# A change to a kernel

A Trainium2 kernel in raw Bass. Each change is traced through the code before it is run; then its result is given, and at the end why.

## The inputs

From the reference program:

~~~python
D_MODEL = 1024
BATCH = 1
SEQ = 256
DEPTH = 2
HEAD_DIM = 64
MOBA_HEADS = 8
MOBA_BLOCK = 256
MOBA_TOPK = 3
SB_HEADS = 8
MLA_HEADS = 8
MLA_Q_LORA = 256
MLA_KV_LORA = 128
MLA_NOPE = 64
MLA_ROPE = 32
MLA_V = 64
MLA_QK = MLA_NOPE + MLA_ROPE
ROPE_THETA = 500000.0
PARTIAL_ROT = HEAD_DIM // 4
Q_BLOCK = 128
D_FF = 2816
N_BRANCH = 3
BRANCH_W = 512
N_SUB = 3
EPS = 1e-6
MOBA_W = MOBA_HEADS * HEAD_DIM
SB_W = SB_HEADS * HEAD_DIM
SPLIT_1 = 3 * MOBA_W
SPLIT_2 = SPLIT_1 + 3 * SB_W
SPLIT_3 = SPLIT_2 + MLA_Q_LORA
SPLIT_4 = SPLIT_3 + MLA_KV_LORA
SPLIT_5 = SPLIT_4 + MLA_ROPE
N_IN = SPLIT_5 + N_BRANCH * D_MODEL
ROPE_THETA_2 = 10000.0
NORM_EPS = 1e-6
BIG = 1e9
NSA_HEADS = 8
NSA_KV_GROUPS = 2
NSA_HEADS_PER_GROUP = NSA_HEADS // NSA_KV_GROUPS
CMP_BLOCK = 32
CMP_STRIDE = 16
CMP_HIDDEN = 256
SLC_BLOCK = 64
SLC_TOPK = 16
WINDOW = 512
NSA_WIDTH = NSA_HEADS * HEAD_DIM
NSA_KV_WIDTH = NSA_KV_GROUPS * HEAD_DIM
DIFF_HEADS = 4
DIFF_QK_WIDTH = DIFF_HEADS * 2 * HEAD_DIM
def setup_inputs(seed=0):
    out = dict(first_inputs(seed))
    for name, value in second_inputs(seed + 1).items():
        if name != "x":
            out[name + "_2"] = value
    return out
def setup_inputs(seed=0):
    import zlib
    import numpy as np
    out = dict(_drawn_inputs(seed))
    spreads = {}
    factors = {'mla_q_norm': 4.281,
     'cmp_pos_k_2': 25.289,
     'cmp_k_w2_2': 2.675,
     'cmp_pos_v_2': 5.178,
     'diff_lq1_2': 4.712,
     'diff_lk1_2': 8.0,
     'diff_lq2_2': 3.483,
     'diff_lk2_2': 8.0,
     'diff_subln_2': 4.208,
     'sgu_norm_2': 8.0,
     'b_merge_2': 8.0,
     'sgu_b_2': 3.443,
     'ffn_norm_2': 2.92}
    for name, (base, spread) in spreads.items():
        noise = np.random.default_rng([zlib.crc32(name.encode()), seed]).standard_normal(out[name].shape)
        drawn = base * np.exp(spread * noise) if base else spread * noise
        out[name] = __import__('jax').numpy.asarray(drawn.astype(out[name].dtype))
    for name, factor in factors.items():
        out[name] = (out[name] * factor).astype(out[name].dtype)
    return out
~~~

## The kernel

This version passes the check below. Parts that the changes do not touch are left out, as marked.

~~~python
import math
from collections import Counter
from contextlib import ExitStack, contextmanager
import numpy as np
import concourse.bass as bass
from concourse import mybir
F32 = mybir.dt.float32
F32R = mybir.dt.float32r
I32 = mybir.dt.int32
ALU = mybir.AluOpType
ACT = mybir.ActivationFunctionType
AX = mybir.AxisListType
P = 128
S = 256
D = 1024
KD = D // P
DEPTH = 2
FF = 2816
HD = 64
HEADS = 8
NJ = FF // 256
TW = 2048
RING = 3
EPS = 1e-6
NEG = -1e30
MLA_NOPE, MLA_ROPE = 64, 32
MLA_QK = MLA_NOPE + MLA_ROPE
C_CMP, N_CMP = 32, (S - 32) // 16 + 1
G = 2
FFN_TILES = 3 * NJ
MIX1_TILES = 39
MIX2_TILES = 42
B1_TILES = 2 * FFN_TILES + MIX1_TILES
B2_TILES = MIX2_TILES + FFN_TILES
N_TILES = DEPTH * (B1_TILES + B2_TILES)
ADA_PER_SUB = 24
ADA_UNITS = DEPTH * 3 * ADA_PER_SUB
CONSTS = {}
_at = 0
for _name, _w in [("ident", 128), ("inv1024", 128), ("negmask", 256), ("cmask", 30), ("cmask01", 30),
                  ("invf", 1), ("rsign", 1), ("eps", 1), ("lam_init", 4)]:
    CONSTS[_name] = (_at, _at + _w)
    _at += _w
N_CONST = _at
N_MATRICES = CONSTS["invf"][0]
BLOCK1 = {}
_at = 0
for _name, _w in [("neg_lower", 128), ("neg_ones", 128),
                  ("inv256", 128), ("inv128", 128), ("negmask_sb", 384)]:
    BLOCK1[_name] = (_at, _at + _w)
    _at += _w
N_BLOCK1 = _at
BLOCK2 = {}
_at = 0
for _name, _w in [("inv128", 128), ("b_merge", 24), ("subln", 1), ("sgu_norm", 4),
                  ("lvec", 256), ("sgu_b", 512), ("sgu_wT", 512), ("w2k", 256), ("w2v", 128), ("pos", 32)]:
    BLOCK2[_name] = (_at, _at + _w)
    _at += _w
N_BLOCK2 = _at
PAR1 = {}
_at = 0
for _name, _w in [("ada_b", 72), ("norm_pre", 24), ("norm_post", 24), ("b_gate", 24), ("q_norm", 2), ("kv_norm", 1)]:
    PAR1[_name] = (_at, _at + _w)
# ... lines 64 to 70 stand in the diff
    37, "g_chunks": 22, "gates": 12, "gt_ready": 2, "gu_free": 22, "gb_ready": 22, "ga_ready": 22, "ub_ready": 22, "ua_ready": 22, "h_ready": 27, "hh_ready": 3, "hi_ready":
    105, "kr_ready": 1, "l_ready": 8, "lo_ready": 105, "m_free": 6, "merges": 6, "mh_ready": 2, "ml_ready": 2,
    "o_ready": 24, "p_ready": 16, "pairs": 12, "part_ready": 8, "pj_out": 37, "pt_ready": 16, "r_ready": 8,
    "raw_full0": 35, "raw_full1": 35, "raw_full2": 35, "rope_done": 9, "rot_in0": 1, "rot_in1": 1, "rot_in2": 1, "rot_in3": 1,
    "rot_kr": 1, "rot_mla0": 1, "rot_mla1": 1, "rot_mla2": 1, "rot_mla3": 1, "rstd_ready": 1,
    "s_ready": 16, "sil_ready": 22, "sm_ready": 16, "sp_ready": 8, "sq_ready": 2, "stat_ready": 1,
    "bank_done": 8, "t2_ready": 27, "t_ready": 16, "tile_used": 105, "w_ready": 8, "x_ready": 9, "y_ready":
    12, "yhi_ready": 12, "z_ready": 8, "zm_ready": 8,
    "bsq_ready": 12,
    "ga_rms": 3,
    "gb_rms": 3,
    "x_rms": 6,
    "xsq_ready": 3,
    "u_ready": 9,
    "u1_ready": 3,
    "tr_ready": 12,
    "gcol_ready": 3,
    "grow_out": 3,
    "mods_ready": 3}
LAYER2 = {
    "a_ready": 11, "aux_out": 5, "aux_ready": 5, "cl_ready": 1, "cp_ready": 1, "cs_ready": 1, "ct_out": 1,
    "ct_ready": 2, "cx_ready": 1, "e_ready": 24, "fills": 32, "g_chunks": 11, "gates": 12, "gh_pre": 1,
    "gh_ready": 1, "gl_ready": 1, "gu_free": 11, "gb_ready": 11, "ga_ready": 11, "ub_ready": 11, "ua_ready": 11, "h_ready": 16, "hi_ready": 75, "hx_ready": 2,
    "lam_exp": 1, "lam_pre": 1, "lo_ready": 75, "m_free": 6, "merges": 6, "mh_ready": 2, "mix_done": 1,
    "ml_ready": 2, "o_ready": 20, "odt_ready": 4, "oh_ready": 4, "ol_ready": 1, "p_ready": 20, "pairs": 8,
    "part_ready": 2, "pj_out": 32, "pt_ready": 20, "raw_full0": 25, "raw_full1": 25, "raw_full2": 25,
    "rope_done": 8, "rot_in0": 2, "rot_in1": 2, "rot_in2": 2, "rot_in3": 2, "rstd_ready": 2, "s_ready": 24, "sg_ready": 1, "sil_ready": 11,
    "sm_ready": 24, "sq_ready": 2, "stat_ready": 2, "bank_done": 5, "t2_ready": 16, "t_ready": 20,
    "tile_used": 75, "ug_ready": 1, "vq_ready": 1, "vr_ready": 1, "vs_ready": 1, "vsum_ready": 1, "wt_ready":
    1, "x_ready": 6, "xb32_ready": 2, "xb_ready": 2, "y_ready": 8, "yhi_ready": 4,
    "xsq_ready": 2,
    "x_rms": 4,
    "u_ready": 6,
    "u1_ready": 2,
    "tr_ready": 8,
    "mods_ready": 1}
FFN_BODY = {"a_ready": 2, "g_chunks": 2, "gu_free": 2, "gb_ready": 2, "ga_ready": 2, "ub_ready": 2, "ua_ready": 2, "hi_ready": 6, "lo_ready": 6, "raw_full0": 2, "raw_full1": 2,
            "raw_full2": 2, "sil_ready": 2, "tile_used": 6}
ADA_BESIDE_1 = {"ada_used": 6, "ada_full0": 3, "ada_full1": 3}
ADA_BESIDE_2 = {"ada_used": 4, "ada_full0": 2, "ada_full1": 2}
class Tally:
    def __init__(self, eng, sems):
        self.eng, self.sems, self.n, self.loops = eng, sems, Counter(), []
    def value(self, name, n):
        v = n * UNIT.get(name, 1)
        for turn, per in self.loops:
            if per.get(name):
                v = turn * (per[name] * UNIT.get(name, 1)) + v
        return v
    def counts(self, name):
        self.n[name] += 1
        return self.sems[name], UNIT.get(name, 1)
    def next(self, name, k=1):
        self.n[name] += k
        return self.sems[name], self.value(name, self.n[name])
    def nth(self, name, n):
        assert n >= 1, (name, n)
        return self.sems[name], self.value(name, n)
    @contextmanager
    def loop(self, count, per):
        before = Counter(self.n)
        with self.eng.Fori(0, count) as turn:
            self.loops.append((turn, per))
            yield turn
            self.loops.pop()
        for name in set(self.n) | set(per):
            made = self.n[name] - before[name]
            assert made in (0, per.get(name, 0)), (name, made)
            if made or not self.loops:
                self.n[name] = before[name] + per.get(name, 0) * count
def build(nc, w, ada, xin, cin, posin, const_in, block1_in, par1_in, block2_in, norms2_in, final_in, out):
    ctx = ExitStack()
    with ctx:
        def sb(name, shape, dt=F32):
            return ctx.enter_context(nc.sbuf_tensor(name, [P] + list(shape), dt))
        raw = sb("raw", [RING, TW])
        whi = sb("whi", [RING, TW], F32R)
        wlo = sb("wlo", [RING, TW], F32R)
        x = sb("x", [2, D])
        hx = sb("hx", [2, KD, S], F32R)
# ... lines 151 to 158 left out
        merged = sb("merged", [KD, S])
        set_a = sb("set_a", [20, S])
# ... lines 161 to 164 left out
        rstd = sb("rstd", [2, S])
# ... lines 166 to 181 left out
        nmax = sb("nmax", [2, 2])
        esum = sb("esum", [2, 2])
        rsum = sb("rsum", [2, 2])
        gts = sb("gts", [2, 24])
        kcT = sb("kcT", [30])
        vcm = sb("vcm", [2, HD])
        cml = sb("cml", [3, 16])
        lam = sb("lam", [8])
        gate_b = sb("gate_b", [24])
        idle = sb("idle", [384], F32R)
        spare = sb("spare", [1])
        ps = ctx.enter_context(nc.psum_tensor("ps", [P, 8, 512], F32))
        def c(name, rows=P):
            a, b = CONSTS[name]
            return const[0:rows, a:b]
        def c1(name):
            a, b = BLOCK1[name]
            return blk[:, a:b]
        def c2(name):
            a, b = BLOCK2[name]
            return blk[:, a:b]
        def p1(name, i=0, n=None):
            a, b = PAR1[name]
            return par1[:, a + i:a + i + n] if n else par1[:, a:b]
        sq = set_a[:, 0:8, :]
        res = set_a[:, 0:8, :].rearrange("p (t c) s -> p t (c s)", t=2)
        unit_x = set_a[:, 8:16, :].rearrange("p (t c) s -> p t (c s)", t=2)
        g_row = set_b[:, 4:8, :].rearrange("p c s -> p (c s)")
        h32 = merged
        HI_BY_SCALAR = 5
        H_BANK = (6, 7, 0, 1)
        ACROSS = ((0, 0), (1, 0), (0, 1), (1, 1))
        ALONG = ((0, 0), (0, 1), (1, 0), (1, 1))
        final_row = adat[:, 0, :]
        ident = c("ident")
        stat = ps[:, 6, :].rearrange("p (c s) -> p c s", c=2)
        names = ["raw_full0", "raw_full1", "raw_full2", "hi_ready", "lo_ready", "tile_used",
                 "ada_full0", "ada_full1", "ada_used", "c_ready", "block1_over", "gt_ready", "first_used",
                 "x_ready", "sq_ready", "bank_done", "bsq_ready", "ga_rms", "gb_rms", "xsq_ready", "x_rms", "u_ready", "u1_ready", "tr_ready",
                 "gcol_ready", "grow_out", "mods_ready", "stat_ready", "t2_ready", "hh_ready", "h_ready",
                 "sil_ready", "gu_free", "a_ready", "gb_ready", "ga_ready", "ub_ready", "ua_ready",
                 "pj_out", "rope_done", "rot_in0", "rot_in1", "rot_in2", "rot_in3", "rot_kr",
                 "rot_mla0", "rot_mla1", "rot_mla2", "rot_mla3",
                 "s_ready", "sm_ready", "e_ready", "p_ready", "t_ready", "pt_ready", "o_ready",
                 "yhi_ready", "y_ready",
                 "z_ready", "zm_ready", "l_ready", "sp_ready", "r_ready", "arg_ready", "w_ready",
                 "kr_ready", "m_free", "mh_ready", "ml_ready",
                 "aux_ready", "aux_out", "xb_ready", "cl_ready", "cs_ready", "cx_ready", "cp_ready",
                 "ct_ready", "ct_out", "rstd_ready", "vsum_ready", "ug_ready", "vr_ready", "oh_ready", "ol_ready",
                 "vs_ready", "sg_ready", "gh_pre", "gh_ready", "gl_ready", "lam_pre", "lam_exp",
                 "ang_ready", "tab_ready", "mix_done", "part_ready",
                 "xb32_ready", "hx_ready", "vq_ready", "odt_ready", "wt_ready"]
        sems = {n: ctx.enter_context(nc.semaphore(n)) for n in names}
        s_load = ctx.enter_context(nc.semaphore("s_load"))
        s_x = ctx.enter_context(nc.semaphore("s_x"))
        s_first = [ctx.enter_context(nc.semaphore(f"s_first{i}")) for i in range(16)]
        s_c = ctx.enter_context(nc.semaphore("s_c"))
        s_idle = ctx.enter_context(nc.semaphore("s_idle"))
        s_const = ctx.enter_context(nc.semaphore("s_const"))
        s_pos = ctx.enter_context(nc.semaphore("s_pos"))
        s_blk1 = ctx.enter_context(nc.semaphore("s_blk1"))
        s_blk2 = ctx.enter_context(nc.semaphore("s_blk2"))
        s_fnorm = ctx.enter_context(nc.semaphore("s_fnorm"))
        s_final = ctx.enter_context(nc.semaphore("s_final"))
        s_out = ctx.enter_context(nc.semaphore("s_out"))
        block = ctx.enter_context(nc.Block())
        def q_moba(h, lo, hi):
            return set_a[64 * (h % 2):64 * (h % 2) + 64, h // 2, lo:hi]
        def k_moba(h, lo, hi):
            return set_a[64 * (h % 2):64 * (h % 2) + 64, 4 + h // 2, lo:hi]
        va = set_a[:, 8:12, :].rearrange("p (t c) s -> p t (c s)", t=2)
        vb = set_b[:, 8:12, :].rearrange("p (t c) s -> p t (c s)", t=2)
        vm = set_a[:, 16:20, :].rearrange("p (t c) s -> p t (c s)", t=2)
        def q_sb(h, lo, hi):
            return set_b[64 * (h % 2):64 * (h % 2) + 64, h // 2, lo:hi]
        def k_sb(h, lo, hi):
            return set_b[64 * (h % 2):64 * (h % 2) + 64, 4 + h // 2, lo:hi]
        def q_mla(h, lo, hi):
            return set_a[0:MLA_QK, h, lo:hi]
        def k_mla(h, lo, hi):
# ... lines 262 to 267 stand in the diff
        cq_raw = set_a[:, 12:15, :]
        kr = merged[64:96, 7, :]
        gs = ff[:, :, :]
        a32 = ff[:, 2:4, :]
        last_gates = set_b[:, 0:4, :]
        gate_sum = set_b[:, 0:2, :]
        up_sum = set_b[:, 2:4, :]
        x2 = set_a[:, 16:20, :].rearrange("p (i g) s -> p i g s", i=2)
        v_slc = set_a[:, 12:14, :]
        v_win = set_a[:, 14:16, :]
        def nsa_head(u):
            return 2 * (u // 4) + u % 2
        def nsa_branch(u):
            return u % 4 // 2
        def q_nsa(u, lo, hi):
            h = nsa_head(u)
            return set_a[64 * (h % 2):64 * (h % 2) + 64, 4 + h // 2, lo:hi]
        def k_nsa(u, lo, hi):
            h = nsa_head(u)
            return set_a[64 * (h % 2):64 * (h % 2) + 64, 8 + 2 * nsa_branch(u) + h // 4, lo:hi]
        pcT = merged[0:N_CMP, :, :].rearrange("p a (b t) -> p (a b) t", b=2)
        od = set_a[:, 8:12, :]
        odt = set_a[:, 12:16, :]
        sq_od = set_a[:, 16:20, :]
        u_act = set_a[:, 0:4, :]
        vg = set_a[:, 4:8, :].rearrange("p (t c) s -> p t (c s)", t=2)
        hid = [bufC[0:32, i, 0:256] for i in range(2)]
        gT = bufC[0:32, 1, 0:256]
        xb32 = [t[:, :, :].rearrange("p a b -> p (a b)")[:, 0:480] for t in (bufA, bufB)]
        xhi = [smallhi[:, :], yhi[:, 1, :, :].rearrange("p a s -> p (a s)")]
        xlo = [smalllo[:, :], ylo[:, 1, :, :].rearrange("p a s -> p (a s)")]
        hidT = [bufA[:, 1, 128 + 64 * i:192 + 64 * i].rearrange("p (a b) -> p a b", a=2)[:, :, 0:30] for i in range(2)]
        early = adat[:, :, :].rearrange("p a (c s) -> p (a c) s", s=S)
        late = cact[:, :].rearrange("p (c s) -> p c s", s=S)
        def gates_at(n, half):
            return early[:, 4 * half:4 * half + 4, :] if n == 1 else late if (n, half) == (2, 1) else gs
        cmpl = bufB[:, 0, 0:240]
        first_ada = [raw[:, 1 + i // 2, (i % 2) * D:(i % 2 + 1) * D] for i in range(4)]
        first_ada += [t.rearrange("p a s -> p (a s)") for t in
                      (set_b[:, 0:4, :], set_b[:, 4:8, :], set_b[:, 8:12, :], set_a[:, 16:20, :],
                       merged[:, 0:4, :], merged[:, 4:8, :], ff[:, :, :])]
        first_ada += [adat[:, 0, :], adat[:, 1, :]]
        first_ada += [first_ada[2], first_ada[3], first_ada[4]]
        class Instance:
            def __init__(self, q, k, units, scale, turns, values, pair_units, rows, double_turn, fused=False,
                         halves=True):
                self.q, self.k, self.units, self.scale = q, k, units, scale
                self.turns, self.values, self.pair_units = turns, values, pair_units
                self.rows, self.double_turn, self.fused = rows, double_turn, fused
                self.halves = halves
        def head_values(v, h, kb):
            return v[:, kb, HD * h:HD * h + HD]
        moba = Instance(q_moba, k_moba, 8, HD ** -0.5, 8, lambda u, kb: head_values(va, u, kb), 2,
                        lambda u: (64 * (u % 2), 64 * (u % 2) + 64), True)
        mla = Instance(q_mla, k_mla, 8, MLA_QK ** -0.5, 8, lambda u, kb: head_values(vm, u, kb), 2,
                       lambda u: (64 * (u % 2), 64 * (u % 2) + 64), False, halves=False)
        stick = Instance(q_sb, k_sb, 8, 1.0, 0, lambda u, kb: head_values(vb, u, kb), 2,
                         lambda u: (64 * (u % 2), 64 * (u % 2) + 64), False)
        nsa = Instance(q_nsa, k_nsa, 16, HD ** -0.5, 16,
                       lambda u, kb: (v_slc, v_win)[nsa_branch(u)][:, kb, 128 + HD * (u // 8):128 + HD * (u // 8) + HD], 4,
                       lambda u: (64 * (u % 2), 64 * (u % 2) + 64), True)
        diff = Instance(q_sb, k_sb, 8, HD ** -0.5, 4, lambda u, kb: vb[:, kb, 128 * u:128 * u + 128], 1,
                        lambda u: (0, 128), False, fused=True)
        @block.sync
        def _(sp):
            sp.dma_start(cact[:, :], cin.partition_broadcast(P)).then_inc(s_c, 16)
            for i in (0, 3):
                sp.dma_start(first_ada[i], ada[i]).then_inc(s_first[i], 16)
            sp.dma_start(raw[:, 0, :], w[0]).then_inc(sems["raw_full0"], 16)
            for i in (6, 9, 12):
                sp.dma_start(first_ada[i], ada[i]).then_inc(s_first[i], 16)
            for i in (13, 14, 15):
                sp.wait_ge(sems["first_used"], i - 10)
                sp.dma_start(first_ada[i], ada[i]).then_inc(s_first[i], 16)
            for j, used in ((1, 2), (2, 15)):
                sp.wait_ge(sems["first_used"], used)
                sp.dma_start(raw[:, j, :], w[j]).then_inc(sems[f"raw_full{j}"], 16)
            T = Tally(sp, sems)
            def load(at, j):
                sp.dma_start(raw[:, j, :], w[bass.ds(at, 1), :, :].rearrange("a p n -> p (a n)"))\
                    .then_inc(sems[f"raw_full{j}"], 16)
            def load_ffn(first):
                with sp.Fori(0, NJ) as turn:
                    for j in range(RING):
                        sp.wait_ge(sems["lo_ready"], first + turn * RING + j + 1)
                        load(first + turn * RING + (RING + j), j)
            def load_mixer(first, tiles, beside):
                for k in range(tiles):
                    sp.wait_ge(sems["lo_ready"], first + k + 1)
                    load(first + (k + RING), k % RING)
                    beside(k)
            def exchange(dst, src, heads, half, ready):
                for head in heads:
                    for a, b in ((head, head + half), (head + half, head)):
                        sp.dma_start(dst[a:a + half], src[b:b + half]).then_inc(sems[ready], 16)
            def taken(n):
                sp.wait_ge(*T.nth("pj_out", T.n["pj_out"] + n))
            def beside_block1(k):
                if 1 <= k <= 4:
                    i = k - 1
                    taken(1 + i)
                    exchange(rot_k[i], set_a[:, 2 * i:2 * i + 2, :], (0, HD), HD // 8, f"rot_in{i}")
                elif k == 15:
                    taken(15)
                    exchange(rot_kr, kr, (0,), MLA_ROPE // 2, "rot_kr")
                elif k in (17, 18):
# ... lines 374 to 379 stand in the diff
                    taken(1 + i)
                    exchange(set_a[:, 4 + 2 * i:6 + 2 * i, :], set_a[:, 2 * i:2 * i + 2, :], (0, HD), HD // 2, f"rot_in{i}")
                elif k in (4, 5):
                    i = k - 4
                    taken(4 + 2 * i)
                    exchange(rot_k[i], set_a[:, 8 + 2 * i:10 + 2 * i, :], (0, HD), HD // 2, f"rot_in{2 + i}")
                elif k in (9, 12, 13, 14):
                    i = (9, 12, 13, 14).index(k)
                    taken((9, 12, 13, 14)[i])
                    sp.wait_ge(*T.nth("rope_done", T.n["rope_done"] + (4, 4, 4, 5)[i]))
                    exchange(rot_sb[i], set_b[:, 2 * i:2 * i + 2, :], (0, HD), HD // 2, f"rot_in{i}")
            with T.loop(DEPTH, LAYER1) as layer:
                load_ffn(layer * B1_TILES)
                load_mixer(layer * B1_TILES + FFN_TILES, MIX1_TILES, beside_block1)
                load_ffn(layer * B1_TILES + (FFN_TILES + MIX1_TILES))
            with T.loop(DEPTH - 1, LAYER2) as layer:
                load_mixer(layer * B2_TILES + DEPTH * B1_TILES, MIX2_TILES, beside_block2)
                load_ffn(layer * B2_TILES + (DEPTH * B1_TILES + MIX2_TILES))
            at = DEPTH * B1_TILES + (DEPTH - 1) * B2_TILES
            load_mixer(at, MIX2_TILES, beside_block2)
            with sp.Fori(0, NJ - 1) as turn:
                for j in range(RING):
                    sp.wait_ge(sems["lo_ready"], turn * RING + (at + MIX2_TILES + j + 1))
                    load(turn * RING + (at + MIX2_TILES + RING + j), j)
            for i in range(4):
                t, at = i // 2, slice(i % 2 * 512, i % 2 * 512 + 512)
                sp.wait_ge(s_final, i + 1)
                sp.dma_start(out[:, t, at], res[:, t, at]).then_inc(s_out, 16)
            sp.wait_ge(s_out, 64)
        @block.tensor
        def _(pe):
            T = Tally(pe, sems)
            mm = nc.tensor.matmul
            free6 = [None]
            fresh_h = [False]
            def blocks(out_ap, pairs, start=True, stop=True, skip=False):
                last = None
                for i, (sh, sl, mh, ml) in enumerate(pairs):
                    first, end = i == 0, i == len(pairs) - 1
                    mm(out_ap, sh, mh, start=start and first, stop=False, skip_group_check=skip)
                    mm(out_ap, sh, ml, start=False, stop=False, skip_group_check=skip)
                    last = mm(out_ap, sl, mh, start=False, stop=stop and end, skip_group_check=skip)
                return last
            def tile():
                slot = T.n["lo_ready"] % RING
                pe.wait_ge(*T.next("lo_ready"))
                return slot
            def wait_bank6():
                if free6[0]:
                    pe.wait_ge(*T.nth(*free6[0]))
            def open_fill():
                k = T.n["fills"]
                T.n["fills"] += 1
                if k >= 2:
                    pe.wait_ge(*T.nth("pj_out", k - 1))
                return 4 + k % 2
            def features(bank, slot, width=256, chunks=2):
                if fresh_h[0]:
                    for k in range(KD):
                        pe.wait_ge(*T.next("h_ready"))
                        for i in range(chunks):
                            col = k * width + i * P
                            last = blocks(ps[:, bank, i * S:(i + 1) * S],
                                          [(whi[:, slot, col:col + P], wlo[:, slot, col:col + P],
                                            hhi[:, k, :], hlo[:, k, :])],
                                          start=(k == 0 and i == 0), stop=(k == KD - 1), skip=True)
                    fresh_h[0] = False
                    return last
                for i in range(chunks):
                    last = chunk(bank, slot, i, width)
                return last
            def chunk(bank, slot, i, width=256):
                return blocks(ps[:, bank, i * S:(i + 1) * S],
                              [(whi[:, slot, k * width + i * P:k * width + (i + 1) * P],
                                wlo[:, slot, k * width + i * P:k * width + (i + 1) * P],
                                hhi[:, k, :], hlo[:, k, :]) for k in range(KD)])
            def features_around(between):
                slot = tile()
                bank = open_fill()
                chunk(bank, slot, 0)
# ... lines 460 to 486 left out
            def gate_row(i):
                pe.wait_ge(*T.next("gcol_ready"))
                for m in range(KD):
                    last = nc.tensor.transpose(ps[:, 4 + m // 4, m % 4 * P:(m % 4 + 1) * P],
                                               modf[:, i, 16 + m:17 + m].broadcast_to([P, P]), ident)
# ... lines 492 to 494 left out
            def wait_ropes(n):
                pe.wait_ge(*T.next("rope_done", n))
# ... lines 497 to 552 left out
            def attend(ins, beside, before=lambda u: None, first_turn=lambda: None):
                for s in range(ins.units - 2):
                    if s < ins.units:
                        if not ins.halves:
                            scores(ins, (s,))
                        elif s % 2 == 0:
# ... lines 559 to 572 left out
            def sticks(beside):
                for s in range(HEADS + 3):
                    if s < HEADS and s % 2 == 0:
# ... lines 576 to 587 left out
                    if 1 <= s < HEADS:
# ... lines 589 to 602 left out
            def merge_branch(n, bank=6, between=lambda: None):
# ... lines 604 to 608 left out
                elif k >= 1:
# ... lines 610 to 697 left out
            with T.loop(DEPTH, LAYER1):
# ... lines 699 to 722 left out
                def beside_sticks(s):
# ... lines 724 to 738 left out
                    elif s in (1, 3, 6, 7):
                        merge_gate()
                    elif s == 2:
# ... lines 742 to 753 left out
                    elif s == 4:
# ... lines 755 to 771 left out
                    elif s == 5:
                        merge_branch(0)
                    elif s == 8:
# ... lines 775 to 778 left out
                pe.wait_ge(*T.next("kr_ready"))
# ... lines 780 to 803 left out
            with T.loop(DEPTH, LAYER2) as layer:
# ... lines 805 to 859 left out
                for h in range(HEADS):
# ... lines 861 to 870 left out
                for h in range(HEADS):
# ... lines 872 to 879 left out
                def beside_nsa(s):
                    if s in (1, 3):
                        project("tokens")
                    elif s in (5, 7):
                        project("features")
                    elif s in (9, 11, 13):
# ... lines 886 to 905 left out
                def beside_diff(s):
# ... lines 907 to 910 left out
                    elif s in (3, 4):
                        merge_gate()
                    elif s == 5:
# ... lines 914 to 951 left out
        def _(act):
            T = Tally(act, sems)
# ... lines 954 to 986 left out
            def root(n=1, bank=6):
                act.wait_ge(*T.next("stat_ready"))
                A(rstd[:, 0:n, :], ps[:, bank, 0:n * S].rearrange("p (c s) -> p c s", c=n), ACT.Ln, bias=c("eps"))
                act.drain()
                A(rstd[:, 0:n, :], rstd[:, 0:n, :], ACT.Exp, scale=-0.5).then_inc(*T.counts("rstd_ready"))
# ... lines 992 to 1084 left out
            def sticks(n, beside, earlier=0):
                r0, o0 = T.n["r_ready"], T.n["o_ready"] + earlier
                for s in range(HEADS + 3):
                    if s < HEADS:
                        split_ahead()
                    if 2 <= s <= HEADS + 1:
# ... lines 1091 to 1095 left out
                    if s >= HEADS:
# ... lines 1097 to 1100 left out
                    if s < HEADS:
# ... lines 1102 to 1114 left out
                T.n["r_ready"] += HEADS
# ... lines 1116 to 1210 left out
            with T.loop(DEPTH, LAYER1) as layer:
                sublayer_begin(modf[:, 0, 8:16], modf[:, 0, 0:8])
                with act.If(layer < 1):
                    act.wait_ge(sems["raw_full1"], 16)
                    A(whi[:, 1, :], raw[:, 1, :], ACT.Copy).then_inc(sems["hi_ready"], 1)
# ... lines 1216 to 1243 left out
                def beside_sticks(s):
                    if s == 0:
# ... lines 1246 to 1248 left out
                        A(kr, ps[64:96, 4 + T.n["pj_out"] % 2, 0:S], ACT.Copy).then_inc(*T.counts("pj_out"))
# ... lines 1250 to 1253 left out
                    elif s in (1, 3, 5, 6, 7, 8):
                        merge_step({1: 0, 3: 1, 5: 2, 6: 0, 7: 1, 8: 2}[s], 0, s // 6, True)
                    elif s == 2:
# ... lines 1257 to 1262 left out
                    elif s == 4:
# ... lines 1264 to 1294 left out
            with T.loop(DEPTH, LAYER2) as layer:
# ... lines 1296 to 1353 left out
                def beside_nsa(s):
# ... lines 1355 to 1357 left out
                    elif s in (5, 7):
                        tile_done()
                        take(u_act[:, s - 5:s - 3, :])
                    elif s in (9, 11, 13):
# ... lines 1362 to 1372 left out
                def beside_diff(s):
# ... lines 1374 to 1378 left out
                    elif s in (3, 4):
                        gate_into(gs, 0, 0, s - 3, 0)
                    elif s == 5:
# ... lines 1382 to 1434 left out
        def _(v):
            T = Tally(v, sems)
            tt, ts, stt = nc.vector.tensor_tensor, nc.vector.tensor_scalar, nc.vector.scalar_tensor_tensor
            def over(ap, n, axis=1):
                shape = list(ap.shape)
                shape.insert(axis, n)
                return ap.unsqueeze(axis).broadcast_to(shape)
# ... lines 1442 to 1539 left out
            def rope(plain, turned, dst, cos, sin, ready):
                v.wait_ge(*T.next(ready))
                tt(turned, turned, sin, ALU.mult)
                tt(plain, plain, cos, ALU.mult)
                v.drain()
                tt(dst, plain, turned, ALU.add).then_inc(*T.counts("rope_done"))
                v.drain()
# ... lines 1547 to 1556 left out
            def norms(ins, u, factor):
# ... lines 1558 to 1564 left out
                elif ins.fused and u % 2:
# ... lines 1566 to 1599 left out
            def sticks(n, beside):
                w0 = T.n["w_ready"]
                for s in range(HEADS + 3):
                    if 2 <= s <= HEADS + 1:
# ... lines 1604 to 1607 left out
                    if s < HEADS:
# ... lines 1609 to 1614 left out
                    if 1 <= s <= HEADS:
# ... lines 1616 to 1622 left out
                T.n["w_ready"] += HEADS
                T.n["o_ready"] += HEADS
# ... lines 1625 to 1764 left out
            for i in range(16):
                v.wait_ge(s_first[i], 16)
                nc.vector.tensor_tensor_reduce(first_ada[i], first_ada[i], cact[:, :], 1.0, 0.0, ALU.mult, ALU.add,
                                               modc[:, 0, i:i + 1]).then_inc(*T.counts("first_used"))
                if i == 3:
                    v.wait_ge(s_x, 16)
                    for j in range(3):
                        v.nop().then_inc(*T.counts("x_ready"))
                    square_last()
                elif i == 9:
                    split_low()
                elif i == 11:
                    unit_rows()
            v.wait_ge(s_load, 16 * N_LOADS)
            cos1, sin1 = tables[:, 0, :], tables[:, 1, :]
            cosm, sinm = tables[64:96, 2, :], tables[64:96, 3, :]
            with T.loop(DEPTH, LAYER1) as layer:
                nc.vector.tensor_copy(par1[:, :], par1_all[:, bass.ds(layer * N_PAR1, N_PAR1)])
                shift_scale(0)
                new_gain()
                ts(gate_b[:, 0:24], p1("b_gate"), 0.5, None, ALU.mult)
                sublayer_begin()
                ffn(ada_units=3, after=lambda: (gate_of(0, 0.5), new_gate(), shift_scale(1), new_gain()))
                sublayer_begin()
                v.wait_ge(s_const, 16)
                v.wait_ge(s_blk1, 32)
                def rope_moba(i):
                    x_ = set_a[:, 2 * i:2 * i + 2, :]
                    rope(x_, rot_k[i], x_, over(cos1, 2), over(sin1, 2), f"rot_in{i}")
                for i in range(4):
                    tile_done(False)
                    if i:
                        rope_moba(i - 1)
                tile_done(False)
                rope_moba(3)
                tile_done(False)
                T.n["pj_out"] += 6
                def beside_moba(s):
                    tile_done(False)
                    T.n["pj_out"] += 1
                    last_modulation(s)
                e0, _ = attend(moba, 0, beside_moba)
                norms(moba, 5, None)
                masks(moba, 6, e0)
                masks(moba, 7, e0)
                pair_low(0, 1)
                norms(moba, 6, None)
                tile_done(False)
                norms(moba, 7, None)
                last_modulation(6)
                tile_done(False)
                last_modulation(7)
                T.n["pj_out"] += 2
                pair_low(0, 2)
                def rope_q(i):
                    q_ = set_a[64:96, 2 * i:2 * i + 2, :]
                    rope(q_, rot_mla[i], q_, over(cosm, 2), over(sinm, 2), f"rot_mla{i}")
                def beside_sticks(s):
                    if s == 0:
                        tile_done(False)
                        T.n["pj_out"] += 1
                        T.n["sq_ready"] += 2
                        pair_low(0, 3)
                        root()
                        for i in range(3):
                            g = p1("q_norm", i, 1) if i < 2 else p1("kv_norm")
                            stt(out=set_a[:, 4 + i, :], in0=cq_raw[:, i, :], scalar=g, in1=rstd[:, i // 2, :],
                                op0=ALU.mult, op1=ALU.mult).then_inc(*T.counts("t2_ready"))
                        v.drain()
                        for i in range(3):
                            v.wait_ge(*T.next("hh_ready"))
                            tt(smalllo[:, i * S:(i + 1) * S], set_a[:, 4 + i, :],
                               smallhi[:, i * S:(i + 1) * S].bitcast(F32), ALU.subtract)\
                                .then_inc(*T.counts("h_ready"))
                    elif s == 8:
                        if T.n["lo_ready"] < T.n["tile_used"] + RING:
                            split_low()
                    elif s in (1, 3, 5, 6, 7, 9):
                        merge_step({1: 0, 3: 1, 5: 2, 6: 0, 7: 1, 9: 2}[s], 0, s // 6, True)
                    elif s == 2:
                        tile_done(False)
                        T.n["pj_out"] += 4
                    elif s == 4:
# ... lines 1848 to 1859 stand in the diff
                def beside_mla(s):
                    merge_step(s % 3, 1, s // 3)
                    if s < 5:
                        last_modulation(16 + s)
                e0, _ = attend(mla, 2, beside_mla)
                norms(mla, 5, None)
                masks(mla, 6, e0)
                masks(mla, 7, e0)
                pair_low(2, 1)
                norms(mla, 6, None)
                last_modulation(21)
                merge_step(0, 2, 0)
                norms(mla, 7, None)
                pair_low(2, 2)
                merge_step(1, 2, 0)
                pair_low(2, 3)
                last_merge(lambda half: last_modulation(22 + half))
                output_projection(False, lambda: (gate_of(1, 1.0), new_gate(), shift_scale(2), new_gain()))
                sublayer_begin()
                ffn(ada_units=2, ada_if=layer < DEPTH - 1, after=lambda: (gate_of(2, 0.5), new_gate()))
            v.nop().then_inc(*T.counts("block1_over"))
            v.wait_ge(*T.next("tab_ready"))
            cos2, sin2 = tables2[:, 0, :], tables2[:, 1, :]
            with T.loop(DEPTH, LAYER2) as layer:
                nc.vector.tensor_copy(norms2[:, :], norms2_all[:, bass.ds(layer * 16, 16)])
                nc.vector.tensor_copy(lam[:, 6:8], c("lam_init")[:, bass.ds(layer * 2, 2)])
                v.drain()
                new_gain()
                sublayer_begin()
                v.wait_ge(s_blk2, layer * 16 + 16)
                ts(gate_b[:, 0:24], c2("b_merge"), 0.5, None, ALU.mult)
                def rope_copy(i):
                    v.wait_ge(*T.next(f"rot_in{i}"))
                    turned, scaled = set_a[:, 4 + 2 * i:6 + 2 * i, :], rstd[:, :, :]
                    tt(scaled, set_a[:, 2 * i:2 * i + 2, :], over(cos2, 2), ALU.mult)
                    tt(turned, turned, over(sin2, 2), ALU.mult)
                    v.drain()
                    tt(turned, turned, scaled, ALU.add).then_inc(*T.counts("rope_done"))
                    v.drain()
                def rope_diff(i):
                    x_ = set_b[:, 2 * i:2 * i + 2, :]
                    rope(x_, rot_sb[i], x_, over(cos2, 2), over(sin2, 2), f"rot_in{i}")
                lv = c2("lvec")
                for i in range(2):
                    last = nc.vector.tensor_tensor_reduce(lv[:, 128 * i:128 * i + 64], lv[:, 128 * i:128 * i + 64],
                                                          lv[:, 128 * i + 64:128 * i + 128], 1.0, 0.0,
                                                          ALU.mult, ALU.add, lam[:, i:i + 1])
                last.then_inc(*T.counts("lam_pre"))
                for i in range(2):
                    tile_done(False)
                tile_done()
                T.n["pj_out"] += 3
                v.wait_ge(*T.nth("pj_out", T.n["pj_out"]))
                for kind in range(2):
                    pos = c2("pos")[:, 16 * kind:16 * kind + 16]
                    for g in range(G):
                        for half in range(2):
                            src = x2[:, kind, g, 16 * half:16 * half + 240].rearrange("p (n c) -> p c n", c=16)
                            dst = xb32[kind].rearrange("p (c g n) -> p c g n", g=G, n=N_CMP)[:, 8 * half:8 * half + 8, g, :]
                            last = tt(dst, src[:, 0:16:2, :], over(pos[:, 8 * half:8 * half + 8], N_CMP, 2), ALU.add)
                    last.then_inc(*T.counts("xb32_ready"))
                v.wait_ge(*T.next("lam_exp"))
                stt(out=lam[:, 4:5], in0=lam[:, 3:4], scalar=lam[:, 2:3], in1=lam[:, 6:7],
                    op0=ALU.subtract, op1=ALU.subtract)
                tt(lam[:, 5:6], c2("subln"), lam[:, 7:8], ALU.mult)
                for i in range(2):
                    tile_done(False)
                    rope_copy(i)
                    v.wait_ge(*T.next("hx_ready"))
                    tt(xlo[i][:, 0:480], xb32[i], xhi[i][:, 0:480].bitcast(F32), ALU.subtract)\
                        .then_inc(*T.counts("xb_ready"))
                for i in range(8):
                    tile_done(False)
                    if i < 2:
                        k_ = set_a[:, 8 + 2 * i:10 + 2 * i, :]
                        rope(k_, rot_k[i], k_, over(cos2, 2), over(sin2, 2), f"rot_in{2 + i}")
                    elif i == 4:
                        rope_diff(0)
                rope_diff(1)
                T.n["pj_out"] += 10
                v.wait_ge(*T.next("cl_ready"))
                l30 = cmpl.rearrange("p (h a) -> p h a", h=HEADS)
                l15 = cmpl.rearrange("p (a n) -> p a n", n=N_CMP)
                for i in range(2):
                    stt(out=l30[:, i:HEADS:2, :], in0=ps[:, 6 + i, 0:120].rearrange("p (h a) -> p h a", h=HEADS // 2),
                        scalar=HD ** -0.5, in1=over(c("cmask"), HEADS // 2), op0=ALU.mult, op1=ALU.add)
# ... lines 1946 to 1948 left out
                tt(l15, l15, over(cml[:, 0, :], N_CMP, 2), ALU.subtract).then_inc(*T.counts("cs_ready"))
# ... lines 1950 to 1960 left out
                tt(l15, l15, over(cml[:, 2, :], N_CMP, 2), ALU.mult)
                v.drain()
                tt(l30, l30, over(c("cmask01"), HEADS), ALU.mult).then_inc(*T.counts("cp_ready"))
# ... lines 1964 to 1983 left out
                def beside_diff(s):
# ... lines 1985 to 1987 left out
                    elif s == 1:
# ... lines 1989 to 2010 left out
                for i in range(2):
                    root()
                    for j in range(2):
                        tt(odt[:, 2 * i + j, :], od[:, 2 * i + j, :], rstd[:, j, :], ALU.mult)\
# ... lines 2015 to 2022 left out
                for g in range(4):
                    stt(out=set_b[:, g, :].rearrange("p (n t) -> p n t", n=2),
                        in0=sg[:, g, :].rearrange("p (n t) -> p n t", n=2), scalar=c2("sgu_norm")[:, g:g + 1],
                        in1=over(c2("sgu_b")[:, g * P:(g + 1) * P], 2), op0=ALU.mult, op1=ALU.add)
# ... lines 2027 to 2054 left out
        def _(g):
# ... lines 2056 to 2059 left out
            g.wait_ge(sems["first_used"], 16)
            for i in range(2):
                g.dma_start(adat[:, i, :], ada[16 + i]).then_inc(sems[f"ada_full{i}"], 16)
# ... lines 2063 to 2065 left out
            with g.Fori(0, (ADA_UNITS - 16) // 2 - 1) as turn:
                for i in range(2):
                    g.wait_ge(sems["ada_used"], turn * 2 + i + 1)
                    g.dma_start(adat[:, i, :], ada[bass.ds(turn * 2 + (18 + i), 1), :, :]
                                .rearrange("a p n -> p (a n)")).then_inc(sems[f"ada_full{i}"], 16)
            g.wait_ge(sems["block1_over"], 1)
            for l in range(DEPTH):
                if l:
                    g.wait_ge(sems["mix_done"], l)
# ... lines 2075 to 2077 left out
                g.affine_select(out=wt, in_=wt, compare_op=ALU.is_ge, fill=0.0, base=0, pattern=[[0, 4], [1, P]],
                                channel_multiplier=-1).then_inc(sems["wt_ready"], 1)
            g.wait_ge(sems["mix_done"], DEPTH)
# ... lines 2081 to 2137 left out
def weight_tiles(inp):
# ... lines 2139 to 2161 left out
    for l in range(DEPTH):
# ... lines 2163 to 2171 left out
        put(slab(inp["mla_w_uq"][l], 0, HEADS * MLA_QK))
        put(slab(w, gates + 256))
        put(slab(inp["mla_w_ukv"][l], 0, HEADS * P))
# ... lines 2175 to 2263 left out
~~~

## The check

Each version is built for the chip and then run in the instruction-level simulator with its race detector on. The run must end, and the outputs must be finite and agree with the reference within bounds. A version can fail by a data race, a semaphore race, a deadlock, NaN or inf, wrong values, a read of memory that it has not written, or a refusal by the build. The simulator fills memory that was never written with NaN and refuses most reads of bytes that still belong to an earlier tile.

## Change 1, to the kernel above

~~~diff
--- before.py
+++ after.py
@@ -64,7 +64,7 @@
     _at += _w
 N_PAR1 = _at
 N_LOADS = 2
-UNIT = {"rot_in0": 64, "rot_in1": 64, "rot_in2": 64, "rot_in3": 64, "rot_kr": 32, "rot_mla0": 32, "rot_mla1": 32,
+UNIT = {"kr_ready": 16, "rot_in0": 64, "rot_in1": 64, "rot_in2": 64, "rot_in3": 64, "rot_kr": 32, "rot_mla0": 32, "rot_mla1": 32,
         "rot_mla2": 32, "rot_mla3": 32, "raw_full0": 16, "raw_full1": 16, "raw_full2": 16, "ada_full0": 16, "ada_full1": 16}
 LAYER1 = {
     "a_ready": 22, "ada_full0": 36, "ada_full1": 36, "ada_used": 72, "arg_ready": 8, "e_ready": 16, "fills":
@@ -262,6 +262,7 @@
             return set_a[0:MLA_QK, 8 + h, lo:hi]
         rot_k = [merged[:, 2 * i:2 * i + 2, :] for i in range(4)]
         rot_kr = merged[64:96, 6, :]
+        kr_turned = rstd[64:96, 0, :]
         rot_mla = [set_a[64:96, 8 + 2 * i:10 + 2 * i, :] for i in range(4)]
         rot_sb = [set_a[:, 16:18, :], set_a[:, 18:20, :], rstd[:, :, :], set_a[:, 16:18, :]]
         pos_in = bufC[:, 0, 0:S].bitcast(I32)
@@ -374,6 +375,10 @@
                     for i in (0, 1) if k == 17 else (2, 3):
                         taken(17 + i)
                         exchange(rot_mla[i], set_a[64:96, 2 * i:2 * i + 2, :], (0,), MLA_ROPE // 2, f"rot_mla{i}")
+                elif k == 23:
+                    sp.wait_ge(*T.nth("rope_done", T.n["rope_done"] + 9))
+                    sp.dma_start(set_a[64:96, 8:16, :], kr_turned.unsqueeze(1).broadcast_to([32, HEADS, S]))\
+                        .then_inc(sems["kr_ready"], 16)
             def beside_block2(k):
                 if k in (1, 2):
                     i = k - 1
@@ -1848,12 +1853,10 @@
                         T.n["pj_out"] += 6
                         tile_done(False)
                         rope_q(0)
-                    if s in (5, 6, 7):
+                    if s == 3:
+                        rope(kr, rot_kr, kr_turned, cosm, sinm, "rot_kr")
+                    elif s in (5, 6, 7):
                         rope_q(s - 4)
-                    if s == 7:
-                        rope(kr, rot_kr, kr, cosm, sinm, "rot_kr")
-                        nc.vector.tensor_copy(set_a[64:96, 8:16, :], over(kr, HEADS))\
-                            .then_inc(*T.counts("kr_ready"))
                     if s < 8:
                         last_modulation(8 + s)
                 sticks(1, beside_sticks)
~~~

### Trace

1. Hunks in order.
   - `UNIT` gains `"kr_ready": 16`.
   - A new name `kr_turned = rstd[64:96, 0, :]` is added: SBUF, partitions 64-95, 256 fp32.
   - `beside_block1` gains `elif k == 23`: a wait on `rope_done` at +9, then a DMA from `kr_turned`, repeated 8 times, into `set_a[64:96, 8:16, :]`, with `kr_ready` +16.
   - On the vector engine, `rope(kr, rot_kr, ...)` moves from s == 7 to s == 3 and writes `kr_turned`. The `tensor_copy` that spread `kr` and counted `kr_ready` is gone. `rope_q(1..3)` stay at s = 5, 6, 7.

2. Semaphore arithmetic for `kr_ready`.
   - `LAYER1` holds `"kr_ready": 1`, so `value` gives `turn * 16 + 16`. The tensor engine's `pe.wait_ge(*T.next("kr_ready"))` waits for 16 in layer 0 and 32 in layer 1.
   - The DMA adds 16 once per layer through `sems["kr_ready"]`, without the Tally.
   - The loop's assertion accepts `made` equal to 0 on both sync and vector.
   - The Trainium skill's page on DMA says only the full 16 means that all data has landed, and the wait asks for the full 16. The second layer's DMA follows that layer's ropes, which follow layer 0's attention and so the first wait. The values agree.

3. Semaphore arithmetic for `rope_done`.
   - Layer 1 of the model makes four `rope_moba`, one `kr` and four `rope_q`, which is 9 and equals `"rope_done": 9`.
   - The order is now moba 1-4, `kr` fifth (s = 3), `rope_q(0)` sixth (s = 4), and `rope_q(1..3)` seventh to ninth (s = 5, 6, 7).
   - Sync's count inside the loop is 0, so the wait is `turn * 9 + 9`: 9, then 18. It passes only after `rope_q(3)`.
   - Could a tensor wait on a partial count now be met by the wrong rope? The unseen `wait_ropes` calls cannot be read. However, `kr_ready` now implies all nine, and the printed wait for it stands after the sticks section, ahead of the MLA scores. The new order does no harm there.

4. Destination `set_a[64:96, 8:16, :]`.
   - The same bytes are `rot_mla[0..3]`, filled by exchanges at k = 17 and 18, then multiplied and read by `rope_q`.
   - `rope` ends with `tt(dst, plain, turned, ALU.add).then_inc(...)`, so the ninth increment comes after the last read of `rot_mla[3]`. The exchanges themselves were waited for by the ropes.
   - `cq_raw` (chunks 12-14) is read by vector at s == 0, earlier on the same engine. `va` (chunks 8-11) belongs to the finished moba attention.
   - `k_mla(h)` takes rows 0-95. Rows 0-63 lie outside this DMA's partitions, so the ukv evacuation does not meet it. No overlap is left without an order.

5. Source `kr_turned` in `rstd`.
   - Writers of `rstd` here: scalar's `root`, `ACT.Ln` then `ACT.Exp` with `rstd_ready`. Vector's `root()` at s == 0 takes that result, and the three `stt` lines read `rstd[:, i // 2, :]`, followed by `v.drain()`.
   - Is plane 0 still wanted at s == 3? Its last printed readers are those `stt` lines; the new write comes three steps later on the same engine, after the `v.drain()` that follows them and the one inside `rope`.
   - Who overwrites it next? Within the layer loop the next visible writer is a later `root` on scalar. That waits for `stat_ready` from the tensor engine, which stands behind `kr_ready` and so behind the finished DMA read.
   - `rot_sb[2]` and `rope_copy` use `rstd` only in the second block. Left-out lines in the sticks could use `rstd`; none is printed.
   - The DMA sees the written bytes: the fifth increment precedes the ninth, and every `rope` drains.

6. Inputs of the moved rope.
   - `kr` is `merged[64:96, 7, :]`, written by scalar at s == 0 with `pj_out`, the fifteenth chunk (6 + 6 + 2 + 1).
   - `rot_kr` is written at k == 15 after `taken(15)`, and `rope` waits on `rot_kr`, 32 per layer: two DMAs of 16. That wait covers `kr` as well.
   - Moving it earlier only shortens the life of both in `merged`, which `merge_step` fills later.
   - All operands start at partition 64: `kr`, `rot_kr`, `cosm`, `sinm`, `kr_turned`. The hang over two SBUF inputs in different quadrants cannot arise.

7. Can vector block for ever at s == 3?
   - The exchange at k == 15 needs 16 tiles split and 15 chunks taken. Vector has passed 15 `tile_done` calls by s == 0, one per used tile, and splitting runs up to RING = 3 tiles ahead.
   - The next step, s == 4, already required `rot_mla0`, issued at k == 17, later in the same sync stream. The new wait therefore asks for something earlier than a wait that comes one step on.

8. Can sync block for ever at k == 23?
   - Entry needs `lo_ready` at first + 24. By then `load(first + 26, 2)` has been issued. While sync waits for the ninth rope, tiles 27 on are not loaded.
   - Tile use in the sticks, from the printed steps: indexes 0-14 through s == 0, a gate 15 (s = 1), uq 16 (s = 2), a gate 17 (s = 3), ukv 18 (s = 4), a merge 19 (s = 5), gates 20 and 21 (s = 6, 7).
   - The weight order `mla_w_uq`, `gates + 256`, `mla_w_ukv` matches. The sum 15 + 12 gates + 2 + 6 merges + 4 output tiles is 39, `MIX1_TILES`.
   - At s == 7 vector splits at most index 21 + 2 = 23, and tiles to 26 are loaded. Three tiles of slack remain before the ninth rope would need an unissued load.
   - In the other direction, index 23 is split on release of index 20 at s = 6, so sync reaches k == 23 and then resumes. If it arrives late, the tensor engine merely waits on `kr_ready`.

9. Legality of the DMA.
   - Both sides have shape [32, 8, 256] in fp32; the partition is dim 0 on both; the source repeats with step 0 in dim 1. The Trainium skill's DMA page allows a source to repeat, and the destination names each element once.
   - Runs are 1 KiB, 8 per partition, far below the descriptor limit. Sync issues it with no cast.

10. Weighing. No printed line yields a fault. The riskiest new access is the DMA write over the `rot_mla` bytes, closed by the wait for the ninth `rope_done`. Next is the loan of `rstd` plane 0, closed by the drain after the reads at s == 0 and by `kr_ready` before the next `root`. Remaining doubt lies in left-out lines that might touch `rstd` during the sticks. The forecast is a pass.

Verdict before the run: it passes the check (chance of passing: 88 in 100).

### Result

The version passed the check. It also gave the right result on a Trainium2 chip.

## Why change 1 passed

A near version failed with a data race:

~~~text
RaceCondition: Single-core race (core 0)
WRITE(merged) without proper synchronization with prior op READ(merged) that updates kr_ready to 16, but this WRITE only waited on kr_ready >= 0. The prior op is SDMA packets on HWDGE queue of SP (qSPDynamicHW) engines 0,1,2,3,4,5,6,7,8,9,10,11,12,13,14,15 (#95 on engine 0).
Prior Instruction I-373 :  SP DMACopy wait:S[rope_done]>=R[SP_tmp_370] out=[dt.float32@set_a_set+329728:[[5120, 32], [256, 8], [1, 256]]] in=[dt.float32@merged_set+132864:[[2048, 32], [0, 8], [1, 256]]] queue=qSPDynamicHW mode=Copy oob_is_err=True cce_op=AluOpType.bypass single_packet=False ant_dge_precooked=False  update:S[kr_ready]+=16
[cut]
~~~

From that version to this one:

~~~diff
--- before.py
+++ after.py
@@ -263,4 +263,5 @@
         rot_k = [merged[:, 2 * i:2 * i + 2, :] for i in range(4)]
         rot_kr = merged[64:96, 6, :]
+        kr_turned = rstd[64:96, 0, :]
         rot_mla = [set_a[64:96, 8 + 2 * i:10 + 2 * i, :] for i in range(4)]
         rot_sb = [set_a[:, 16:18, :], set_a[:, 18:20, :], rstd[:, :, :], set_a[:, 16:18, :]]
@@ -377,5 +378,5 @@
                 elif k == 23:
                     sp.wait_ge(*T.nth("rope_done", T.n["rope_done"] + 9))
-                    sp.dma_start(set_a[64:96, 8:16, :], kr.unsqueeze(1).broadcast_to([32, HEADS, S]))\
+                    sp.dma_start(set_a[64:96, 8:16, :], kr_turned.unsqueeze(1).broadcast_to([32, HEADS, S]))\
                         .then_inc(sems["kr_ready"], 16)
             def beside_block2(k):
@@ -1854,5 +1855,5 @@
                         rope_q(0)
                     if s == 3:
-                        rope(kr, rot_kr, kr, cosm, sinm, "rot_kr")
+                        rope(kr, rot_kr, kr_turned, cosm, sinm, "rot_kr")
                     elif s in (5, 6, 7):
                         rope_q(s - 4)
~~~

The DMA that replaces the vector `tensor_copy` reads its source late: sync issues it only after the ninth `rope_done`, and only the tensor engine is printed waiting on `kr_ready`. The source must therefore stay unwritten until someone behind `kr_ready` writes it.

The near version read `kr`, which is `merged[64:96, 7, :]`. Its message names that read: `merged_set+132864` is 64 × 2048 + 7 × 256, and the later WRITE(merged) waited only on `kr_ready >= 0`. The message is cut before the writer; it is likely a `merge_step` of the second half, which starts at s = 6 and ends at s = 9 on vector. In the kernel before the change, vector read `kr` itself at s == 7, and its later waits, such as the one on `gt_ready`, cover that read before its s = 9 step; they do not cover a DMA read.

`kr_turned = rstd[64:96, 0, :]` moves the source out of `merged`, so the last read of `kr` is again a vector instruction, now at s == 3. `rstd` is free: `LAYER1` gives `rstd_ready` and `stat_ready` one count per layer, its `stt` readers run at s == 0, and the next `root` in the layer loop waits for `stat_ready` from the tensor engine, likely behind its `kr_ready` wait; after the last layer `rope_copy` in the second block writes it next. That this DMA read is unordered with a later write that has not waited on `kr_ready` comes from the message.

The trace in hindsight. The forecast was right. Steps 5 and 6 decided it: step 5 followed the loan of `rstd` plane 0 to its next writer in the layer loop, and step 6 saw that `kr` and `rot_kr` leave use earlier in `merged`. The trace did not spell out that a DMA reading `merged` directly would meet the merge writes.



Recounted: nine ropes, 15 chunks by s == 0, 32 for `rot_kr`, 39 tiles, and loads up to 26 against splits up to 23 all hold. Step 8's tile indexes and step 5's claim that `stat_ready` stands behind `kr_ready` rest partly on left-out lines. The simulator's pass settles step 10's doubt about hidden `rstd` use in its schedule; the chip's right result is a separate observation.

To carry over. When an engine copy becomes a DMA, find the next writer of the DMA's source and check that it is ordered after the DMA's read, as here by a wait, directly or through another engine, on that DMA's semaphore.
